# Transformer block with convolution, attention and two mixture-of-experts layers

A Trainium2 kernel in raw Bass, and a series of changes to it. Each change is traced through the code, then its result is given.

The kernel runs one block as five instruction streams: `sp` loads weights, `pool` and `dve` do elementwise work, `act` evaluates activation functions and `pe` does the matmuls. Weight blocks pass through a `ring` of six slots, and matmul results through eight `psum` banks. In each mixture-of-experts layer a loop of `PAIRS` trips handles two experts at a time: a selection matrix gathers their tokens, `products` multiplies by the gate, up and down weights, and a scatter adds the result into `hT`. Named semaphores order the streams against each other, with the expert loops' waits written as counts in the pair number `n`; some semaphores receive one increment at the start, so that their waits count from 1.

## The inputs

The reference program's inputs, by name, type and shape:

~~~text
x: float32 [1, 512, 1024]
c: float32 [1, 1024]
ctx: float32 [1, 256, 1024]
c_ctx: float32 [1024]
w_mod: float32 [1, 1024, 6144]
b_mod: float32 [1, 6144]
norm1_g: float32 [1, 1024]
norm2_g: float32 [1, 1024]
final_g: float32 [1024]
conv_w_pw1: float32 [1, 1024, 2048]
conv_b_pw1: float32 [1, 2048]
conv_w_dw: float32 [1, 31, 1024]
conv_b_dw: float32 [1, 1024]
conv_ln_g: float32 [1, 1024]
conv_ln_b: float32 [1, 1024]
conv_w_pw2: float32 [1, 1024, 1024]
conv_b_pw2: float32 [1, 1024]
dn_w_in: float32 [0, 1024, 4128]
dn_conv_w: float32 [0, 5, 3072]
dn_a_log: float32 [0, 2, 8]
dn_dt_bias: float32 [0, 2, 8]
dn_norm_g: float32 [0, 128]
dn_w_o: float32 [0, 1024, 1024]
mlp_w1: float32 [1, 1024, 4096]
mlp_w2: float32 [1, 4096, 1024]
c_2: float32 [1, 1024]
ctx_2: float32 [1, 256, 1024]
c_ctx_2: float32 [1024]
ada_w_2: float32 [2, 1024, 6144]
ada_b_2: float32 [2, 6144]
norm_mix_2: float32 [2, 1024]
norm_ffn_2: float32 [2, 1024]
attn_w_in_2: float32 [1, 1024, 2560]
attn_q_norm_2: float32 [1, 64]
attn_k_norm_2: float32 [1, 64]
lam_q1_2: float32 [1, 64]
lam_k1_2: float32 [1, 64]
lam_q2_2: float32 [1, 64]
lam_k2_2: float32 [1, 64]
attn_subln_2: float32 [1, 128]
attn_w_out_2: float32 [1, 1024, 1024]
conv_w_in_2: float32 [1, 1024, 3072]
conv_w_2: float32 [1, 3, 1024]
conv_w_out_2: float32 [1, 1024, 1024]
router_w_2: float32 [2, 1024, 16]
moe_w_gate_2: float32 [2, 16, 1024, 1024]
moe_w_up_2: float32 [2, 16, 1024, 1024]
moe_w_down_2: float32 [2, 16, 1024, 1024]
~~~

## The kernel

This version passes the check below. Parts that the changes do not touch are left out, as marked.

~~~python
from contextlib import ExitStack
import numpy as np
import concourse.bass as bass
from concourse import mybir
F32 = mybir.dt.float32
ALU = mybir.AluOpType
ACT = mybir.ActivationFunctionType
AX = mybir.AxisListType
P = 128
D = 1024
DT = D // P
N = 512
NT = N // P
NC = 256
CT = NC // P
NK = N + NC
SEGS = 8
SEG = 64
TAPS = 31
PAD = TAPS // 2
SEGP = SEG + 2 * PAD
HEADS = 6
HD = 64
QKW = HEADS * 2 * HD
E = 16
CAP = 2 * N // E
PAIRS = E // 2
EPS = 1e-6
N_VEC = 25
LAM_INIT = 0.2
RING = 6
BLK = DT * N
COL = {}
# ... lines 34 to 42 left out
VEC_ROWS = [128, 123, 128, 128, 40]
KCOL = {}
# ... lines 45 to 49 left out
KW = _at
def constants():
    k = np.zeros((P, KW), np.float32)
    def put(name, a):
        at, w = KCOL[name]
        k[:, at:at + w] = a
# ... lines 56 to 78 left out
def block_kernel(nc, A, out):
    def blk(w, r0, c0):
        return w[r0:r0 + D, c0:c0 + N].rearrange("(k p) n -> p k n", p=P)
# ... lines 82 to 85 left out
    def tiles(engines):
        t0 = len(tile_by)
        tile_by.extend(engines)
        return t0
    def add(src, release, slot=None):
        n = len(stream)
        stream.append((src, n % RING if slot is None else slot))
        owner_release.append(release)
        return n
    def add_mod(rnd):
        return [add(blk(mods[rnd // 3], 0, (rnd % 3) * 2048 + q * N), ("mod_row", rnd + 1)) for q in range(4)]
    T_X = tiles(["dve"] * 8)
    T_V = tiles(["dve"] * 2)
    B_MOD = {0: add_mod(0)}
    T_PW1 = tiles(["act"] * 16)
    B_PW1 = {}
    def add_pw1(b):
        last = T_PW1 + 8 * b + 8
        B_PW1[b] = (add(blk(A["conv_w_pw1"][0], 0, D + b * N), ("tile_done", last - 1)),
                    add(blk(A["conv_w_pw1"][0], 0, b * N), ("tile_done", last)))
# ... lines 106 to 121 left out
    T_C = tiles(["dve"] * 8)
    B_IN = []
    units = []
    IN_ORDER = [[("q", i) for i in range(4)],
# ... lines 126 to 140 left out
    B_CS = add(blk(A["dft_n"], 0, 0), ("tile_done", T_F2 + 2), 5)
    T_WO = tiles(["dve"] * 8)
    B_WO = [add(blk(A["attn_w_out_2"][0], 0, b * N), ("tile_done", T_WO + 4 * b + 4), 4 + b) for b in range(2)]
    FIRST = len(stream)
    assert FIRST % RING == 0
    T_O = {}
    order_o = []
    T_R, T_H = {}, {}
    def add_route(layer):
        logits_t = tiles(["dve"])
        T_H[layer] = tiles(["dve"] * 8)
        turns = tiles(["dve"] * 3)
        T_R[layer] = [logits_t, turns, turns + 1, turns + 2]
# ... lines 154 to 162 left out
    T_OO = tiles(["dve"] * 8)
# ... lines 164 to 166 left out
    T_OUT = tiles(["dve"] * 8)
    SECOND = len(stream)
    MOE_BLOCKS = 12 * PAIRS
# ... lines 170 to 173 left out
    MOE_LOADS = {}
# ... lines 175 to 188 left out
    with ExitStack() as ctx:
        def sb(name, shape, dt=F32):
            return ctx.enter_context(nc.sbuf_tensor(name, shape, dt))
        S = {}
        def sem(name):
            S[name] = ctx.enter_context(nc.semaphore(name))
            return S[name]
        psum = ctx.enter_context(nc.psum_tensor("psum", [P, 8, 512], F32))
        STAT, MISC = 6, 7
# ... lines 198 to 201 left out
        K = sb("K", [P, KW])
# ... lines 203 to 225 left out
        def const(name):
            at, w = KCOL[name]
            return K[:, at:at + w]
        ident, cos, sin = const("ident"), const("cos"), const("sin")
        def slot_ap(slot):
            return ring[:, slot * BLK:(slot + 1) * BLK].rearrange("p (k n) -> p k n", k=DT)
        def carve(base, at, *shape):
            n = int(np.prod(shape))
            v = base[:, at:at + n]
            if len(shape) == 2:
                v = v.rearrange("p (a b) -> p a b", a=shape[0])
            if len(shape) == 3:
                v = v.rearrange("p (a b c) -> p a b c", a=shape[0], b=shape[1])
            return v
# ... lines 240 to 277 left out
        for name in (
# ... lines 279 to 287 left out
            "soft_exp", "aff_ready", "pos_ready", "acc_zero",
            "sel_ready", "gsel_ready", "gathered", "xs_act", "xs_dve", "gselT_done", "gselT_sb",
            "gate_done", "up_done", "down_done", "sil_ready", "a_ready", "aT_done", "aT_act", "aT_dve",
            "y_act", "y_dve", "scattered", "acc_added",
        ):
            sem(name)
        FREE = {"act": S["act_free"], "dve": S["dve_free"]}
        def emptied(t0):
            return lambda j: (FREE[tile_free[t0 + j][0]], tile_free[t0 + j][1])
        def arrived(eng, n):
            slot, value = landed_at[n]
            eng.wait_ge(landed[slot], value)
            return slot_ap(stream[n][1])
        NORM1, LN, NORM2, FINAL, CTXN, MIX0, FFN0, MIX1, FFN1 = range(9)
        BIASED = {NORM1: 0, LN: 1, NORM2: 2, CTXN: 3, MIX0: 4, FFN0: 5, MIX1: 6, FFN1: 7}
        block = ctx.enter_context(nc.Block())
        @block.sync
        def _(sp):
            def load(n):
                src, slot = stream[n]
                if prev_of[n] is not None:
                    name, value = owner_release[prev_of[n]]
                    sp.wait_ge(S[name], value)
                sp.dma_start(slot_ap(slot), src).then_inc(landed[slot], 16)
            def load_experts(layer):
                for s in range(RING):
                    own = [n for n in range(FIRST if layer == 0 else SECOND) if stream[n][1] == s][-1]
                    name, value = owner_release[own]
                    sp.wait_ge(S[name], value)
                if layer == 0:
                    sp.wait_ge(S["pv_done"], HEADS)
                s0 = 0 if layer == 0 else SECOND % RING
                gate, up, down = (A[f"moe_w_{x}_2"][layer].rearrange("e (k p) n -> e p k n", p=P)
                                  for x in ("gate", "up", "down"))
                with sp.Fori(0, PAIRS) as i:
                    n = i + PAIRS * layer
                    plan = [(gate, 0, "up_done", 2 * n + 1), (gate, 1, "down_done", 2 * n),
                            (up, 0, "down_done", 2 * n + 1), (up, 1, "gate_done", 2 * n + 1),
                            (down, 0, "gate_done", 2 * n + 2), (down, 1, "up_done", 2 * n + 2)]
                    for m, (w, half, name, value) in enumerate(plan):
                        sp.wait_ge(S[name], value)
                        for e in range(2):
                            slot = (s0 + 2 * m + e) % RING
                            src = w[bass.ds(2 * i + e, 1), :, :, half * N:(half + 1) * N]
                            sp.dma_start(slot_ap(slot), src.rearrange("e p k n -> p (e k) n"))\
                                .then_inc(landed[slot], 16)
            for n in range(FIRST):
                load(n)
            load_experts(0)
            for n in range(FIRST, SECOND):
                if prev_of[n] is not None and n < FIRST + RING:
                    sp.wait_ge(S["down_done"], 2 * PAIRS + 1)
                    src, slot = stream[n]
                    sp.dma_start(slot_ap(slot), src).then_inc(landed[slot], 16)
                else:
                    load(n)
            load_experts(1)
            for t in range(NT):
                sp.wait_ge(*emptied(T_OUT)(2 * t + 1))
                sp.dma_start(out[0, t * P:(t + 1) * P, :], out_tok[:, t, :]).then_inc(S["stored"], 16)
            sp.wait_ge(S["stored"], 16 * NT)
        @block.gpsimd
        def _(pool):
            link_n = [0]
            def link(ins):
                link_n[0] += 1
                ins.then_inc(S["pool_link"], 1)
                pool.wait_ge(S["pool_link"], link_n[0])
# ... lines 356 to 373 left out
            def make_gain(n, v, part, g):
                if made:
                    pool.wait_ge(S["gains"], made[-1])
                link(pool.tensor_scalar(gain1[:, :], modv[:, v, part:part + 8], 1.0, None, ALU.add))
                made.append(len(made) + 1)
                pool.tensor_tensor(gain[:, n, :], gain1[:, :], vecT[:, COL[g[0]] + g[1]:COL[g[0]] + g[1] + 8],
                                   ALU.mult).then_inc(S["gains"], 1)
            def glu(j):
                pool.wait_ge(*emptied(T_PW1 + 2 * j)(1))
                if j == 0:
                    pool.wait_ge(S["pads_zero"], 5)
                pool.tensor_tensor(upad[:, j, :, PAD:PAD + SEG],
                                   glu_a[:, j % 2, :].rearrange("p (s w) -> p s w", s=SEGS),
                                   glu_s[:, j % 2, :].rearrange("p (s w) -> p s w", s=SEGS),
                                   ALU.mult).then_inc(S["u_ready"], 1)
# ... lines 389 to 413 left out
        def _(act):
            S_ = S
# ... lines 416 to 418 left out
            def rows(dst, src):
                nonlocal n_vec
                act.dma_start(dst, src).then_inc(S_["vec_in"], 16)
                n_vec += 1
# ... lines 423 to 450 left out
            def link(ins):
                link_n[0] += 1
                ins.then_inc(S["act_link"], 1)
                act.wait_ge(S["act_link"], link_n[0])
            def squares(n, src, ready, width=N):
                for j in range(DT):
                    g = DT * n + j
                    act.wait_ge(*ready(j))
                    if g >= 2:
                        act.wait_ge(S["sq_used"], g - 1)
                    act.activation(sq[:, g % 2, 0:width], src[:, j, :], ACT.Square).then_inc(S["sq_ready"], 1)
            def root(n, width=N):
                act.wait_ge(S["sq_used"], DT * n + DT)
                if n:
                    act.wait_ge(S["scaled"], DT * n)
                act.activation(rms[:, 0:width], psum[:, STAT, 0:width], ACT.Sqrt, bias=eps[:, 0:1])\
                    .then_inc(S["rms_ready"], 1)
            def shift(n, dst, bias, func=ACT.Identity):
                for j in range(DT):
                    act.wait_ge(S["scaled"], DT * n + j + 1)
                    act.activation(dst[:, j, :], dst[:, j, :], func, bias=bias[:, j:j + 1]).then_inc(S["h_ready"], 1)
            def mod_row(rnd):
                act.wait_ge(S["mod_row"], rnd + 1)
                act.activation(mod_rows[:, :], psum[:, MISC, :], ACT.Copy).then_inc(S["mod_row_sb"], 1)
            def mod_turned(rnd):
                act.wait_ge(S["mod_turned"], rnd + 1)
                if rnd:
                    act.wait_ge(S["mod_ready"], rnd)
                picks = [[0], [1, 2], [1]][rnd // 3]
                view = psum[:, MISC, :].rearrange("p (j q c) -> p q j c", j=4, q=4)
                for m, c in enumerate(picks):
                    act.activation(mod_raw[:, m, :].rearrange("p (q j) -> p q j", q=4), view[:, :, :, c], ACT.Copy)\
                        .then_inc(S["mod_raw_ready" if m == len(picks) - 1 else "act_link"], 1)
                    if m < len(picks) - 1:
                        link_n[0] += 1
                        act.wait_ge(S["act_link"], link_n[0])
            act.sem_inc(S["y_act"], 1)
            act.wait_ge(FREE["dve"], T_V + 2)
            act.wait_ge(S["pads_zero"], 5)
            act.activation(cpad[:, :, 0:3], vecT[:, 0:24].rearrange("p (i k) -> p k i", i=3), ACT.Silu)\
                .then_inc(S["c_silu"], 1)
            squares(NORM1, xT, emptied(T_X))
            root(NORM1)
            mod_row(0)
            mod_turned(0)
            act.wait_ge(S["mod_ready"], 1)
            shift(NORM1, hT, modv[:, 0, 0:8])
            def pw1(j):
                for m, dst in enumerate((glu_s, glu_a)):
                    t = T_PW1 + 2 * j + m
                    act.wait_ge(S["tile_done"], t + 1)
                    if j >= 2:
                        act.wait_ge(S["u_ready"], j - 1)
                    col = COL["b_pw1"] + (8 if m == 0 else 0) + j
                    act.activation(dst[:, j % 2, :], psum[:, t % 6, :], ACT.Sigmoid if m == 0 else ACT.Identity,
                                   bias=vecT[:, col:col + 1]).then_inc(FREE["act"], 1)
            for j in range(4):
                pw1(j)
            mod_row(1)
            pw1(4)
            mod_turned(1)
            for j in range(5, 8):
                pw1(j)
            for rnd in range(2, 7):
                mod_row(rnd)
                mod_turned(rnd)
# ... lines 517 to 561 left out
            def unit_root(u):
                w = NC if units[u][0] == "c" else N
                act.wait_ge(S["qk_stat"], u + 1)
                if u:
                    act.wait_ge(S["qk_normed"], u)
                act.activation(rms[:, 0:w], psum[:, STAT, 0:w], ACT.Sqrt, bias=eps[:, 0:1]).then_inc(S["qk_rms"], 1)
# ... lines 568 to 593 left out
            def head_out(h):
                act.wait_ge(S["pv_done"], h + 1)
                if h:
                    act.wait_ge(S["o_ready"], h)
                act.activation(o_sb, psum[:, STAT, :], ACT.Copy).then_inc(S["o_in"], 1)
                act.activation(sq[:, 0, :], psum[:, STAT, :], ACT.Square).then_inc(S["o_in"], 1)
                act.wait_ge(S["o_stat"], h + 1)
                act.activation(rms[:, :], psum[:, MISC, :], ACT.Sqrt, bias=eps[:, 0:1]).then_inc(S["o_rms"], 1)
            for it in range(4 * HEADS + 1):
                if it < 4 * HEADS:
                    if it >= 2:
                        act.wait_ge(S["attn_ready"], it - 1)
                    for m in range(2):
                        act.wait_ge(S["neg_max"], it + 1)
                        act.activation(prob[:, 2 * (it % 2) + m, :],
                                       psum[:, 2 * m:2 * m + 2, :].rearrange("p a b -> p (a b)")[:, 0:NK], ACT.Exp,
                                       bias=small[:, 2 + m:3 + m],
                                       accum_out=small[:, 4 + 2 * (it % 2) + m:5 + 2 * (it % 2) + m])\
                            .then_inc(S["probs"], 1)
                if it:
                    turn_in(it - 1)
                    if it % 4 == 0:
                        head_out(it // 4 - 1)
            squares(FFN0, xT, emptied(T_WO))
            root(FFN0)
            shift(FFN0, hT, modv[:, 1, 24:32])
            def softmax(layer):
                act.wait_ge(*emptied(T_R[layer][1])(0))
                act.activation(aff[:, :, :], logits[:, :, :], ACT.Exp).then_inc(S["soft_exp"], 1)
            def experts(layer):
                with act.Fori(0, PAIRS) as i:
                    n = i + PAIRS * layer
                    act.wait_ge(S["gathered"], 2 * n + 1)
                    act.activation(xsT[:, 0:4, :], psum[:, 6, :].rearrange("p (a b) -> p a b", a=4), ACT.Copy)\
                        .then_inc(S["xs_act"], 1)
                    act.wait_ge(S["gate_done"], 2 * n + 1)
                    act.wait_ge(S["a_ready"], 2 * n + 1)
                    act.activation(sil[:, 0, :], psum[:, 0, :], ACT.Silu).then_inc(S["sil_ready"], 1)
                    act.wait_ge(S["gselT_done"], n + 2)
                    act.activation(gselT, psum[:, 6, :], ACT.Copy).then_inc(S["gselT_sb"], 1)
                    act.wait_ge(S["gate_done"], 2 * n + 2)
                    act.activation(sil[:, 1, :], psum[:, 1, :], ACT.Silu).then_inc(S["sil_ready"], 1)
                    act.wait_ge(S["aT_done"], 2 * n + 1)
                    act.activation(aeT[:, 0:4, :], psum[:, 6, :].rearrange("p (a b) -> p a b", a=4), ACT.Copy)\
                        .then_inc(S["aT_act"], 1)
                    act.wait_ge(S["down_done"], 2 * n + 2)
                    act.activation(y_sb[:, 0:N], psum[:, 4, :], ACT.Copy).then_inc(S["y_act"], 1)
            softmax(0)
            experts(0)
            squares(MIX1, xT, lambda j: (S["x_moe"], j + 1))
            root(MIX1)
            act.wait_ge(S["mod_ready"], 9)
            shift(MIX1, hT, modv[:, 3, 0:8])
            for j in range(DT):
                t = T_O[j]
                act.wait_ge(S["tile_done"], t + 1)
                if j >= 2:
                    act.wait_ge(*emptied(T_O[j - 2] + 1)(0))
                act.activation(cg[:, j % 2, :], psum[:, t % 6, :], ACT.Copy).then_inc(FREE["act"], 1)
            squares(FFN1, xT, emptied(T_OO))
            root(FFN1)
            shift(FFN1, hT, modv[:, 3, 24:32])
            softmax(1)
            experts(1)
        @block.tensor
        def _(pe):
            def begin(t):
                if t >= 6:
                    e, v = tile_free[t - 6]
                    pe.wait_ge(FREE[e], v)
                return psum[:, t % 6, :]
            def dense(t, w, col, src, kts, width=N, start=True, stop=True, ready=None):
                bank = psum[:, t % 6, :]
                for k in range(kts):
                    if ready is not None:
                        pe.wait_ge(*(ready(k) if callable(ready) else (S[ready[0]], ready[1] + k + 1)))
                    ins = pe.matmul(bank[:, 0:width], w[:, k, col:col + P], src(k), start=start and k == 0,
                                    stop=stop and k == kts - 1)
                return ins
            def turn_tile(t, parts, ready=None):
                bank = begin(t)
                if ready is not None:
                    pe.wait_ge(*ready)
                for m, (src, p) in enumerate(parts):
                    w = src.shape[-1]
                    ins = pe.transpose(bank[0:w, m * P:m * P + p], src, ident[0:p, 0:p])
                ins.then_inc(S["tile_done"], 1)
            def norm_stat(n, width=N):
                if n:
                    pe.wait_ge(S["rms_ready"], n)
                for j in range(DT):
                    g = DT * n + j
                    pe.wait_ge(S["sq_ready"], g + 1)
                    ins = pe.matmul(psum[:, STAT, 0:width], const("ones_d"), sq[:, g % 2, 0:width], start=j == 0,
                                    stop=j == DT - 1)
                    ins.then_inc(S["sq_used"], 1)
            def mod_gemv(rnd):
                ws = [arrived(pe, n) for n in B_MOD[rnd]]
                if rnd == 0:
                    pe.wait_ge(S["c_silu"], 1)
                else:
                    pe.wait_ge(S["mod_raw_ready"], rnd)
                for k in range(DT):
                    for q in range(4):
                        ins = pe.matmul(psum[32 * q:32 * q + 32, MISC, :], cpad[:, k, :], ws[q][:, k, :],
                                        start=k == 0, stop=k == DT - 1, skip_group_check=True)
                ins.then_inc(S["mod_row"], 1)
            def mod_turn(rnd):
                pe.wait_ge(S["mod_row_sb"], rnd + 1)
                for j in range(4):
                    ins = pe.transpose(psum[:, MISC, j * P:(j + 1) * P], mod_rows[:, j * P:(j + 1) * P], ident)
                ins.then_inc(S["mod_turned"], 1)
            for name in ("up_done", "down_done", "gselT_done"):
                pe.sem_inc(S[name], 1)
            pe.wait_ge(S["const_in"], 16)
            pe.wait_ge(S["x_in"], 16)
            for j in range(DT):
                turn_tile(T_X + j, [(x_tok[:, t, j * P:(j + 1) * P], P) for t in range(NT)])
            pe.wait_ge(S["vec_in"], 16 * N_VEC)
            turn_tile(T_V, [(vec_rows[0:VEC_ROWS[g], g, :], VEC_ROWS[g]) for g in range(4)])
            turn_tile(T_V + 1, [(vec_rows[0:VEC_ROWS[4], 4, :], VEC_ROWS[4])])
            norm_stat(NORM1)
            mod_gemv(0)
            mod_turn(0)
            def pw1(j):
                ws = B_PW1[j // 4]
                for m in range(2):
                    t = T_PW1 + 2 * j + m
                    begin(t)
                    w = arrived(pe, ws[m])
                    dense(t, w, (j % 4) * P, lambda k: hT[:, k, :], DT,
                          ready=("h_ready", 0) if j == 0 and m == 0 else None).then_inc(S["tile_done"], 1)
            for j in range(4):
                pw1(j)
            mod_gemv(1)
            pw1(4)
            mod_turn(1)
            for j in range(5, 8):
                pw1(j)
            for rnd in range(2, 7):
                mod_gemv(rnd)
                mod_turn(rnd)
            pe.wait_ge(S["rms_ready"], 1)
# ... lines 737 to 853 left out
            def attn_turn(it):
                pe.wait_ge(S["attn_ready"], it + 1)
                if it:
                    pe.wait_ge(S["aT_sb"], 2 * it)
                for k in range(6):
                    ins = pe.transpose(psum[:, 4 + k // 4, (k % 4) * P:(k % 4 + 1) * P],
                                       attn[:, it % 2, k * P:(k + 1) * P], ident)
                ins.then_inc(S["attn_turned"], 1)
# ... lines 862 to 869 left out
            def head_stat(h):
                pe.wait_ge(S["o_in"], 2 * h + 2)
                if h:
                    pe.wait_ge(S["o_rms"], h)
                pe.matmul(psum[:, MISC, :], const("ones_v"), sq[:, 0, :], start=True, stop=True)\
                    .then_inc(S["o_stat"], 1)
# ... lines 876 to 894 left out
            def route(layer):
                n = FFN0 if layer == 0 else FFN1
                t = T_R[layer][0]
                begin(t)
                for k in range(DT):
                    pe.wait_ge(S["h_ready"], 8 * BIASED[n] + k + 1)
                    ins = pe.matmul(psum[0:E, t % 6, :], rw[:, layer, k, :], hT[:, k, :], start=k == 0, stop=k == DT - 1)
                ins.then_inc(S["tile_done"], 1)
                for m in range(8):
                    tt, half = divmod(m, 2)
                    turn_tile(T_H[layer] + m, [(hT[:, 4 * half + j, tt * P:(tt + 1) * P], P) for j in range(4)])
                t = T_R[layer][1] - 1
                pe.wait_ge(FREE["dve"], tile_free[T_R[layer][0]][1])
                begin(t + 1)
                for m in range(NT):
                    ins = pe.transpose(psum[:, (t + 1) % 6, m * E:(m + 1) * E], lgT[:, m * P:(m + 1) * P],
                                       ident[0:E, 0:E])
                ins.then_inc(S["tile_done"], 1)
                pe.wait_ge(S["aff_ready"], layer + 1)
                begin(t + 2)
                for m in range(NT):
                    ins = pe.transpose(psum[0:E, (t + 2) % 6, m * P:(m + 1) * P], aff[:, m, :], ident)
                ins.then_inc(S["tile_done"], 1)
                pe.wait_ge(S["pos_ready"], layer + 1)
                begin(t + 3)
                for m in range(NT):
                    ins = pe.transpose(psum[:, (t + 3) % 6, m * E:(m + 1) * E], left[:, m * P:(m + 1) * P],
                                       ident[0:E, 0:E])
                ins.then_inc(S["tile_done"], 1)
            def experts(layer):
                s0 = 0 if layer == 0 else SECOND % RING
                t = T_R[layer][3]
                for e in ("act", "dve"):
                    pe.wait_ge(FREE[e], [v for x, v in tile_free[:t + 1] if x == e][-1])
                with pe.Fori(0, PAIRS) as i:
                    n = i + PAIRS * layer
                    def pair(m):
                        got = []
                        for e in range(2):
                            slot = (s0 + 2 * m + e) % RING
                            before = MOE_LOADS[layer][slot]
                            pe.wait_ge(landed[slot], 32 * i + 16 * (before + (2 * m + e) // RING + 1))
                            got.append(slot_ap(slot))
                        return got
                    def products(bank, m, src, name):
                        wa, wb = pair(m)
                        for k in range(DT):
                            for e, w in enumerate((wa, wb)):
                                ins = pe.matmul(psum[64 * e:64 * e + 64, bank, :], src[:, k, 64 * e:64 * e + 64],
                                                w[:, k, :], start=k == 0, stop=k == DT - 1, skip_group_check=True)
                        ins.then_inc(S[name], 1)
                    pe.wait_ge(S["sel_ready"], n + 1)
                    pe.wait_ge(S["acc_added"], 8 * n + 1)
                    for fj in range(DT):
                        for tt in range(NT):
                            ins = pe.matmul(psum[:, 6 + fj // 4, (fj % 4) * P:(fj % 4 + 1) * P],
                                            h_tok[:, tt, fj * P:(fj + 1) * P],
                                            sel[:, tt, :, :].rearrange("p a b -> p (a b)"),
                                            start=tt == 0, stop=tt == NT - 1)
                        if fj % 4 == 3:
                            ins.then_inc(S["gathered"], 1)
                    pe.wait_ge(S["xs_act"], n + 1)
                    pe.wait_ge(S["xs_dve"], n + 1)
                    pe.wait_ge(S["a_ready"], 2 * n + 1)
                    products(0, 0, xsT, "gate_done")
                    pe.wait_ge(S["gsel_ready"], n + 1)
                    for tt in range(NT):
                        ins = pe.transpose(psum[:, 6, tt * P:(tt + 1) * P],
                                           gsel[:, tt, :, :].rearrange("p a b -> p (a b)"), ident)
                    ins.then_inc(S["gselT_done"], 1)
                    products(1, 1, xsT, "gate_done")
                    products(2, 2, xsT, "up_done")
                    products(3, 3, xsT, "up_done")
                    pe.wait_ge(S["gselT_sb"], n + 1)
                    for half in range(2):
                        pe.wait_ge(S["a_ready"], 2 * n + 2 + half)
                        for j in range(4):
                            ins = pe.transpose(psum[:, 6 + half, j * P:(j + 1) * P],
                                               act_e[:, half, j * P:(j + 1) * P], ident)
                        ins.then_inc(S["aT_done"], 1)
                    pe.wait_ge(S["aT_act"], n + 1)
                    pe.wait_ge(S["aT_dve"], n + 1)
                    pe.wait_ge(S["y_act"], n + 1)
                    pe.wait_ge(S["y_dve"], n + 1)
                    products(4, 4, aeT, "down_done")
                    products(5, 5, aeT, "down_done")
                    pe.wait_ge(S["y_act"], n + 2)
                    for fj in range(DT):
                        if fj >= 2:
                            pe.wait_ge(S["acc_added"], 8 * n + fj)
                        if fj == 4:
                            pe.wait_ge(S["y_dve"], n + 2)
                        pe.matmul(psum[:, 6 + fj % 2, :], y_sb[:, fj * P:(fj + 1) * P], gselT, start=True, stop=True)\
                            .then_inc(S["scattered"], 1)
            route(0)
            experts(0)
            norm_stat(MIX1)
            oo = FIRST
            def mixed_at(k):
                return emptied(T_O[k] + 2)(0)
            for j in range(DT):
                for m in range(3):
                    t = T_O[j] + m
                    begin(t)
                    w = arrived(pe, oo + 3 * (j // 4) + m)
                    dense(t, w, (j % 4) * P, lambda k: hT[:, k, :], DT,
                          ready=("h_ready", 8 * BIASED[MIX1]) if (j, m) == (0, 0) else None)\
                        .then_inc(S["tile_done"], 1)
            for j in range(DT):
                t = T_OO + j
                begin(t)
                w = arrived(pe, oo + 6 + j // 4)
                dense(t, w, (j % 4) * P, lambda k: mixed[:, k, :], DT,
                      ready=mixed_at if j == 0 else None).then_inc(S["tile_done"], 1)
            norm_stat(FFN1)
            route(1)
            experts(1)
            for m in range(8):
                tt, half = divmod(m, 2)
                turn_tile(T_OUT + m, [(xT[:, 4 * half + j, tt * P:(tt + 1) * P], P) for j in range(4)],
                          ready=(S["x_moe"], 16))
        @block.vector
        def _(dve):
            link_n = [0]
            def link(ins):
                link_n[0] += 1
                ins.then_inc(S["dve_link"], 1)
                dve.wait_ge(S["dve_link"], link_n[0])
            def scale(n, src, dst, gains, width=N):
                if n:
                    dve.wait_ge(S["scaled"], DT * n)
                dve.wait_ge(S["rms_ready"], n + 1)
                link(dve.reciprocal(rstd[:, 0:width], rms[:, 0:width]))
                for j in range(DT):
                    ins = dve.scalar_tensor_tensor(out=dst[:, j, :], in0=src[:, j, :], scalar=gains[:, j:j + 1],
                                                   in1=rstd[:, 0:width], op0=ALU.mult, op1=ALU.mult)
                    ins.then_inc(S["scaled"], 1)
            def vec(name, off=0):
                return vecT[:, COL[name] + off:COL[name] + off + 8]
            def add_to_x(t, g, j):
                dve.wait_ge(S["tile_done"], t + 1)
                dve.scalar_tensor_tensor(out=xT[:, j, :], in0=psum[:, t % 6, :], scalar=g[:, j:j + 1],
                                         in1=xT[:, j, :], op0=ALU.mult, op1=ALU.add).then_inc(FREE["dve"], 1)
            for name in ("a_ready", "y_dve", "acc_added"):
                dve.sem_inc(S[name], 1)
            for j in range(DT):
                dve.wait_ge(S["tile_done"], T_X + j + 1)
                dve.tensor_copy(xT[:, j, :], psum[:, (T_X + j) % 6, :]).then_inc(FREE["dve"], 1)
            dve.wait_ge(S["tile_done"], T_V + 1)
            for g in range(4):
                w = VEC_ROWS[g]
                ins = dve.tensor_copy(vecT[:, g * P:g * P + w], psum[:, T_V % 6, g * P:g * P + w])
                if g < 3:
                    link(ins)
            ins.then_inc(FREE["dve"], 1)
            dve.wait_ge(S["tile_done"], T_V + 2)
            dve.tensor_copy(vecT[:, 4 * P:4 * P + VEC_ROWS[4]], psum[:, (T_V + 1) % 6, 0:VEC_ROWS[4]])\
                .then_inc(FREE["dve"], 1)
            dve.wait_ge(FREE["dve"], T_V + 2)
            dve.tensor_scalar(gqk[:, 0:1], vecT[:, COL["q_g"]:COL["q_g"] + 1], HD ** -0.5, None, ALU.mult)
            dve.tensor_copy(gqk[:, 1:2], vecT[:, COL["k_g"]:COL["k_g"] + 1])
            link(dve.tensor_scalar(gqk[:, 2:3], vecT[:, COL["subln"]:COL["subln"] + 1], 1.0 - LAM_INIT, None, ALU.mult))
            dve.wait_ge(S["small_in"], 16 * 6)
            for m in range(2):
                dve.tensor_tensor_reduce(out=lam_pr[:, :], in0=lam_in[:, 2 * m, :], in1=lam_in[:, 2 * m + 1, :],
                                         scale=1.0, scalar=0.0, op0=ALU.mult, op1=ALU.add,
                                         accum_out=lam[:, m:m + 1]).then_inc(S["lam_sum"], 1)
                dve.wait_ge(S["lam_sum"], m + 1)
            dve.wait_ge(S["gains"], 1)
            scale(NORM1, xT, hT, gain[:, 0, :])
            for j in range(DT):
                dve.wait_ge(S["u_ready"], j + 1)
                acc = cv[:, j, :].rearrange("p (s w) -> p s w", s=SEGS)
                for k in range(TAPS):
# ... lines 1069 to 1167 left out
            def head_norm(h):
                dve.wait_ge(S["o_rms"], h + 1)
                link(dve.reciprocal(rstd[:, :], rms[:, :]))
                dve.scalar_tensor_tensor(out=hT[:, h, :], in0=o_sb, scalar=gqk[:, 2:3], in1=rstd[:, :], op0=ALU.mult,
                                         op1=ALU.mult).then_inc(S["o_ready"], 1)
                dve.wait_ge(S["o_ready"], h + 1)
# ... lines 1174 to 1186 left out
                def wide(ap):
                    return ap.unsqueeze(2).to_broadcast([P, NT, E])
# ... lines 1189 to 1197 left out
                ps = psum[:, (t + 1) % 6, 0:NT * E].rearrange("p (a b) -> p a b", a=NT)
                link(dve.tensor_reduce(small[:, 16:20], ps, AX.X, ALU.max))
                dve.tensor_tensor(lt, ps, wide(small[:, 16:20]), ALU.subtract).then_inc(FREE["dve"], 1)
                dve.wait_ge(S["soft_exp"], layer + 1)
                link(dve.tensor_reduce(small[:, 20:24], aff[:, :, :], AX.X, ALU.add))
                link(dve.reciprocal(small[:, 24:28], small[:, 20:24]))
                dve.tensor_tensor(aff[:, :, :], aff[:, :, :], wide(small[:, 24:28]), ALU.mult)\
                    .then_inc(S["aff_ready"], 1)
                dve.wait_ge(S["tile_done"], t + 3)
                dve.tensor_copy(left[:, :], psum[0:E, (t + 2) % 6, :]).then_inc(FREE["dve"], 1)
                dve.wait_ge(FREE["dve"], tile_free[t + 2][1])
                for r in range(CAP // 8):
                    link(dve.max(top8[:, :], left[:, :]))
                    link(dve.match_replace(left[:, :], top8[:, :], left[:, :], -1.0))
                link(dve.tensor_scalar(affT[:, :], left[:, :], 0.0, None, ALU.is_lt))
                link(dve.tensor_tensor_scan(lgT[:, :], one[0:E, :].to_broadcast([E, N]), affT[:, :], 0.0, ALU.mult,
                                            ALU.add))
                dve.tensor_tensor(left[:, :], lgT[:, :], affT[:, :], ALU.mult).then_inc(S["pos_ready"], 1)
                dve.wait_ge(S["tile_done"], t + 4)
                dve.tensor_copy(pos[:, :, :], psum[:, (t + 3) % 6, 0:NT * E].rearrange("p (a b) -> p a b", a=NT))\
                    .then_inc(FREE["dve"], 1)
                dve.wait_ge(FREE["dve"], tile_free[t + 3][1])
                dve.wait_ge(S["acc_zero"], layer + 1)
            def experts(layer):
                iota = const("iota").unsqueeze(1).unsqueeze(1).to_broadcast([P, NT, 2, CAP])
                def each(src, i):
                    return src[:, :, bass.ds(2 * i, 2)].unsqueeze(3).to_broadcast([P, NT, 2, CAP])
                with dve.Fori(0, PAIRS) as i:
                    n = i + PAIRS * layer
                    dve.wait_ge(S["gselT_done"], n + 1)
                    dve.tensor_tensor(sel, iota, each(pos, i), ALU.is_equal).then_inc(S["sel_ready"], 1)
                    dve.wait_ge(S["sel_ready"], n + 1)
                    dve.tensor_tensor(gsel, sel, each(aff, i), ALU.mult).then_inc(S["gsel_ready"], 1)
                    dve.wait_ge(S["gathered"], 2 * n + 2)
                    dve.tensor_copy(xsT[:, 4:8, :], psum[:, 7, :].rearrange("p (a b) -> p a b", a=4))\
                        .then_inc(S["xs_dve"], 1)
                    for half in range(2):
                        dve.wait_ge(S["up_done"], 2 * n + 2 + half)
                        dve.wait_ge(S["sil_ready"], 2 * n + 1 + half)
                        dve.tensor_tensor(act_e[:, half, :], psum[:, 2 + half, :], sil[:, half, :], ALU.mult)\
                            .then_inc(S["a_ready"], 1)
                    dve.wait_ge(S["aT_done"], 2 * n + 2)
                    dve.tensor_copy(aeT[:, 4:8, :], psum[:, 7, :].rearrange("p (a b) -> p a b", a=4))\
                        .then_inc(S["aT_dve"], 1)
                    dve.wait_ge(S["down_done"], 2 * n + 3)
                    dve.tensor_copy(y_sb[:, N:D], psum[:, 5, :]).then_inc(S["y_dve"], 1)
                    for fj in range(DT):
                        dve.wait_ge(S["scattered"], 8 * n + fj + 1)
                        dve.tensor_tensor(hT[:, fj, :], hT[:, fj, :], psum[:, 6 + fj % 2, :], ALU.add)\
                            .then_inc(S["acc_added"], 1)
                v = 1 if layer == 0 else 3
                dve.wait_ge(S["acc_added"], 8 * PAIRS * (layer + 1) + 1)
                for j in range(DT):
                    dve.scalar_tensor_tensor(out=xT[:, j, :], in0=hT[:, j, :], scalar=modv[:, v, 40 + j:41 + j],
                                             in1=xT[:, j, :], op0=ALU.mult, op1=ALU.add).then_inc(S["x_moe"], 1)
                dve.wait_ge(S["x_moe"], 8 * layer + 8)
            route_all(0)
            experts(0)
            scale(MIX1, xT, hT, gain[:, 5, :])
            dve.memset(zpad[:, 0:1], 0.0)
            link(dve.memset(zpad[:, N + 1:N + 2], 0.0))
            for j in range(DT):
                t = T_O[j]
                dve.wait_ge(S["tile_done"], t + 2)
                dve.wait_ge(FREE["act"], tile_free[t][1])
                dve.tensor_tensor(zpad[:, 1:N + 1], psum[:, (t + 1) % 6, :], cg[:, j % 2, :], ALU.mult)\
                    .then_inc(FREE["dve"], 1)
                dve.wait_ge(FREE["dve"], tile_free[t + 1][1])
                for k in range(3):
                    w = vecT[:, COL["w_conv3"] + 8 * k + j:COL["w_conv3"] + 8 * k + j + 1]
                    if k == 0:
                        link(dve.tensor_scalar(zc, zpad[:, 0:N], w, None, ALU.mult))
                    else:
                        link(dve.scalar_tensor_tensor(out=zc, in0=zpad[:, k:k + N], scalar=w, in1=zc, op0=ALU.mult,
                                                      op1=ALU.add))
                dve.wait_ge(S["tile_done"], t + 3)
                dve.tensor_tensor(mixed[:, j, :], psum[:, (t + 2) % 6, :], zc, ALU.mult).then_inc(FREE["dve"], 1)
            for j in range(DT):
                add_to_x(T_OO + j, modv[:, 3, 16:24], j)
            scale(FFN1, xT, hT, gain[:, 6, :])
            route_all(1)
# ... lines 1279 to 1284 left out
_INS = ["x", "c", "w_mod", "b_mod", "norm1_g", "norm2_g", "final_g", "conv_w_pw1", "conv_b_pw1", "conv_w_dw",
# ... lines 1286 to 1289 left out
def kernel(**inputs):
# ... lines 1291 to 1297 left out
    for name, a in given.items():
        arrays[f"in_{name}_dram"] = a
        aps[name] = nc.dram_tensor(f"in_{name}_dram", a.shape, mybir.dt.from_np(a.dtype), kind="ExternalInput").ap()
    out = nc.dram_tensor("out_0_dram", (1, N, D), F32, kind="ExternalOutput").ap()
# ... lines 1302 to 1305 left out
~~~

## The check

Each version is built for the chip and then run in the instruction-level simulator with its race detector on. The run must end, and the outputs must be finite and agree with the reference within bounds. A version can fail by a data race (a PSUM bank conflict among them), a semaphore race, a deadlock, NaN or inf, wrong values, a read of memory that it has not written, or a refusal by the build. The simulator fills memory that was never written with NaN and refuses most reads of bytes that still belong to an earlier tile.

## Change 1, to the kernel above

~~~diff
--- before.py
+++ after.py
@@ -944,7 +944,7 @@
                                                 w[:, k, :], start=k == 0, stop=k == DT - 1, skip_group_check=True)
                         ins.then_inc(S[name], 1)
                     pe.wait_ge(S["sel_ready"], n + 1)
-                    pe.wait_ge(S["acc_added"], 8 * n + 1)
+                    pe.wait_ge(S["acc_added"], 8 * n)
                     for fj in range(DT):
                         for tt in range(NT):
                             ins = pe.matmul(psum[:, 6 + fj // 4, (fj % 4) * P:(fj % 4 + 1) * P],
@@ -955,7 +955,7 @@
                             ins.then_inc(S["gathered"], 1)
                     pe.wait_ge(S["xs_act"], n + 1)
                     pe.wait_ge(S["xs_dve"], n + 1)
-                    pe.wait_ge(S["a_ready"], 2 * n + 1)
+                    pe.wait_ge(S["a_ready"], 2 * n)
                     products(0, 0, xsT, "gate_done")
                     pe.wait_ge(S["gsel_ready"], n + 1)
                     for tt in range(NT):
~~~

The change lowers two waits of the tensor engine's `experts` loop by one, `acc_added` to `8 * n` and `a_ready` to `2 * n`. Two things are to be checked: whether the gather writes `psum` bank 7 only after the previous pair's last add into `hT` has read it, and whether `products` overwrites banks 0 and 1 only after the previous pair's `sil` activations have read them.

`acc_added` starts at 1 and gains 8 a pair. `8 * n` covers seven adds of the previous pair, including bank 6's last read at `fj` 6; the add at `fj` 7, which reads bank 7, is outside it. The line above, `pe.wait_ge(S["sel_ready"], n + 1)`, waits for this pair's `sel` comparison, queued behind that add. The PSUM page of the Trainium skill calls VectorE's queue strict FIFO and says that an engine instruction's update fires on completion. Once the comparison has completed, the add ahead of it has read bank 7.

`a_ready` starts at 1 and gains 2 a pair, so `2 * n` covers half 0 only, and with it `sil[:, 0, :]` and bank 0. In the previous pair, however, the tensor engine passed `pe.wait_ge(S["a_ready"], 2 * n + 2 + half)` with `half` 1, which there means `2 * n + 1`. That needs both multiplies, and the second waits for `sil_ready` at `2 * n`. Banks 0 and 1 have both been read. At `n` 0 the initial increments alone met the old values.

Verdict: it passes the check.

Result: the version passed the check.

## Change 2, on top of change 1

~~~diff
--- before.py
+++ after.py
@@ -321,9 +321,9 @@
                                   for x in ("gate", "up", "down"))
                 with sp.Fori(0, PAIRS) as i:
                     n = i + PAIRS * layer
-                    plan = [(gate, 0, "up_done", 2 * n + 1), (gate, 1, "down_done", 2 * n),
+                    plan = [(gate, 0, "up_done", 2 * n), (gate, 1, "down_done", 2 * n),
                             (up, 0, "down_done", 2 * n + 1), (up, 1, "gate_done", 2 * n + 1),
-                            (down, 0, "gate_done", 2 * n + 2), (down, 1, "up_done", 2 * n + 2)]
+                            (down, 0, "gate_done", 2 * n + 2), (down, 1, "up_done", 2 * n + 1)]
                     for m, (w, half, name, value) in enumerate(plan):
                         sp.wait_ge(S[name], value)
                         for e in range(2):
@@ -484,7 +484,6 @@
                     if m < len(picks) - 1:
                         link_n[0] += 1
                         act.wait_ge(S["act_link"], link_n[0])
-            act.sem_inc(S["y_act"], 1)
             act.wait_ge(FREE["dve"], T_V + 2)
             act.wait_ge(S["pads_zero"], 5)
             act.activation(cpad[:, :, 0:3], vecT[:, 0:24].rearrange("p (i k) -> p k i", i=3), ACT.Silu)\
@@ -627,9 +626,9 @@
                     act.activation(xsT[:, 0:4, :], psum[:, 6, :].rearrange("p (a b) -> p a b", a=4), ACT.Copy)\
                         .then_inc(S["xs_act"], 1)
                     act.wait_ge(S["gate_done"], 2 * n + 1)
-                    act.wait_ge(S["a_ready"], 2 * n + 1)
+                    act.wait_ge(S["a_ready"], 2 * n)
                     act.activation(sil[:, 0, :], psum[:, 0, :], ACT.Silu).then_inc(S["sil_ready"], 1)
-                    act.wait_ge(S["gselT_done"], n + 2)
+                    act.wait_ge(S["gselT_done"], n + 1)
                     act.activation(gselT, psum[:, 6, :], ACT.Copy).then_inc(S["gselT_sb"], 1)
                     act.wait_ge(S["gate_done"], 2 * n + 2)
                     act.activation(sil[:, 1, :], psum[:, 1, :], ACT.Silu).then_inc(S["sil_ready"], 1)
@@ -703,8 +702,6 @@
                 for j in range(4):
                     ins = pe.transpose(psum[:, MISC, j * P:(j + 1) * P], mod_rows[:, j * P:(j + 1) * P], ident)
                 ins.then_inc(S["mod_turned"], 1)
-            for name in ("up_done", "down_done", "gselT_done"):
-                pe.sem_inc(S[name], 1)
             pe.wait_ge(S["const_in"], 16)
             pe.wait_ge(S["x_in"], 16)
             for j in range(DT):
@@ -926,6 +923,8 @@
                 t = T_R[layer][3]
                 for e in ("act", "dve"):
                     pe.wait_ge(FREE[e], [v for x, v in tile_free[:t + 1] if x == e][-1])
+                if layer == 0:
+                    pe.sem_inc(S["down_done"], 1)
                 with pe.Fori(0, PAIRS) as i:
                     n = i + PAIRS * layer
                     def pair(m):
@@ -967,23 +966,23 @@
                     products(3, 3, xsT, "up_done")
                     pe.wait_ge(S["gselT_sb"], n + 1)
                     for half in range(2):
-                        pe.wait_ge(S["a_ready"], 2 * n + 2 + half)
+                        pe.wait_ge(S["a_ready"], 2 * n + 1 + half)
                         for j in range(4):
                             ins = pe.transpose(psum[:, 6 + half, j * P:(j + 1) * P],
                                                act_e[:, half, j * P:(j + 1) * P], ident)
                         ins.then_inc(S["aT_done"], 1)
                     pe.wait_ge(S["aT_act"], n + 1)
                     pe.wait_ge(S["aT_dve"], n + 1)
-                    pe.wait_ge(S["y_act"], n + 1)
-                    pe.wait_ge(S["y_dve"], n + 1)
+                    pe.wait_ge(S["y_act"], n)
+                    pe.wait_ge(S["y_dve"], n)
                     products(4, 4, aeT, "down_done")
                     products(5, 5, aeT, "down_done")
-                    pe.wait_ge(S["y_act"], n + 2)
+                    pe.wait_ge(S["y_act"], n + 1)
                     for fj in range(DT):
                         if fj >= 2:
-                            pe.wait_ge(S["acc_added"], 8 * n + fj)
+                            pe.wait_ge(S["acc_added"], 8 * n + fj - 1)
                         if fj == 4:
-                            pe.wait_ge(S["y_dve"], n + 2)
+                            pe.wait_ge(S["y_dve"], n + 1)
                         pe.matmul(psum[:, 6 + fj % 2, :], y_sb[:, fj * P:(fj + 1) * P], gselT, start=True, stop=True)\
                             .then_inc(S["scattered"], 1)
             route(0)
@@ -1035,8 +1034,6 @@
                 dve.wait_ge(S["tile_done"], t + 1)
                 dve.scalar_tensor_tensor(out=xT[:, j, :], in0=psum[:, t % 6, :], scalar=g[:, j:j + 1],
                                          in1=xT[:, j, :], op0=ALU.mult, op1=ALU.add).then_inc(FREE["dve"], 1)
-            for name in ("a_ready", "y_dve", "acc_added"):
-                dve.sem_inc(S[name], 1)
             for j in range(DT):
                 dve.wait_ge(S["tile_done"], T_X + j + 1)
                 dve.tensor_copy(xT[:, j, :], psum[:, (T_X + j) % 6, :]).then_inc(FREE["dve"], 1)
@@ -1224,7 +1221,7 @@
                     return src[:, :, bass.ds(2 * i, 2)].unsqueeze(3).to_broadcast([P, NT, 2, CAP])
                 with dve.Fori(0, PAIRS) as i:
                     n = i + PAIRS * layer
-                    dve.wait_ge(S["gselT_done"], n + 1)
+                    dve.wait_ge(S["gselT_done"], n)
                     dve.tensor_tensor(sel, iota, each(pos, i), ALU.is_equal).then_inc(S["sel_ready"], 1)
                     dve.wait_ge(S["sel_ready"], n + 1)
                     dve.tensor_tensor(gsel, sel, each(aff, i), ALU.mult).then_inc(S["gsel_ready"], 1)
@@ -1232,7 +1229,7 @@
                     dve.tensor_copy(xsT[:, 4:8, :], psum[:, 7, :].rearrange("p (a b) -> p a b", a=4))\
                         .then_inc(S["xs_dve"], 1)
                     for half in range(2):
-                        dve.wait_ge(S["up_done"], 2 * n + 2 + half)
+                        dve.wait_ge(S["up_done"], 2 * n + 1 + half)
                         dve.wait_ge(S["sil_ready"], 2 * n + 1 + half)
                         dve.tensor_tensor(act_e[:, half, :], psum[:, 2 + half, :], sil[:, half, :], ALU.mult)\
                             .then_inc(S["a_ready"], 1)
@@ -1246,7 +1243,7 @@
                         dve.tensor_tensor(hT[:, fj, :], hT[:, fj, :], psum[:, 6 + fj % 2, :], ALU.add)\
                             .then_inc(S["acc_added"], 1)
                 v = 1 if layer == 0 else 3
-                dve.wait_ge(S["acc_added"], 8 * PAIRS * (layer + 1) + 1)
+                dve.wait_ge(S["acc_added"], 8 * PAIRS * (layer + 1))
                 for j in range(DT):
                     dve.scalar_tensor_tensor(out=xT[:, j, :], in0=hT[:, j, :], scalar=modv[:, v, 40 + j:41 + j],
                                              in1=xT[:, j, :], op0=ALU.mult, op1=ALU.add).then_inc(S["x_moe"], 1)
~~~

The change drops the initial increments of six semaphores, lowers most of their waits by one, and moves the `down_done` increment into the layer-0 `experts`. Two things are to be checked: whether each wait on those six, changed or kept, still covers the work its reader or writer needs, and whether the moved `down_done` increment can always be reached while `load_experts` waits for it.

Each dropped increment was worth one, and each changed wait falls by one, so it now counts finished work. For example, `up_done` reaches `2 * n` when pair `n - 1` ends `products(3, 3, xsT, "up_done")`, the last reader of the slots that `(gate, 0, "up_done", 2 * n)` refills. Two waits keep their values: `pe.wait_ge(S["acc_added"], 8 * n)` and `pe.wait_ge(S["a_ready"], 2 * n)`. Against counts lower by one they ask for all eight adds and both halves of pair `n - 1`. Those are fed by matmuls already issued, so both waits are stricter and still reachable.

`down_done` keeps exactly one extra increment, so its unchanged waits mean the same counts. `load_experts` first needs it in pair 0, at `(up, 0, "down_done", 2 * n + 1)`. The tensor engine raises it after `route(0)`, which multiplies by `rw`, and before the pair loop, where `pair(m)` first reads expert blocks. Loads below `FIRST` were queued before `load_experts(0)`. Nothing ahead of the increment waits for the load that it releases.

Verdict: it passes the check.

Result: the version passed the check.

## Change 3, on top of change 1

~~~diff
--- before.py
+++ after.py
@@ -955,7 +955,7 @@
                             ins.then_inc(S["gathered"], 1)
                     pe.wait_ge(S["xs_act"], n + 1)
                     pe.wait_ge(S["xs_dve"], n + 1)
-                    pe.wait_ge(S["a_ready"], 2 * n)
+                    pe.wait_ge(S["a_ready"], 2 * n + 1)
                     products(0, 0, xsT, "gate_done")
                     pe.wait_ge(S["gsel_ready"], n + 1)
                     for tt in range(NT):
~~~

The change puts the wait on `a_ready` before `products(0, 0, xsT, "gate_done")` back to `2 * n + 1`, and leaves the gather's wait on `acc_added` at `8 * n`. Two things are to be checked: whether `a_ready` reaches `2 * n + 1` without needing work the tensor engine issues after that wait, and whether `sel_ready` and `acc_added` together order the gather's write of `psum` bank 7 after its last read.

`a_ready` holds 1 from `for name in ("a_ready", "y_dve", "acc_added"):` and gains 2 a pair, so pair `n - 1` leaves it at `2 * n + 1`. Those two increments come from the `act_e` multiplies, fed by products of pair `n - 1`. The tensor engine even waited for the same value there, at `pe.wait_ge(S["a_ready"], 2 * n + 2 + half)` with `half` 1. At `n` 0 the initial increment alone is enough. Nothing issued after the restored wait is needed.

In pair `n - 1` bank 7 is read only by the vector engine: the copies into `xsT[:, 4:8, :]` and `aeT[:, 4:8, :]`, then the adds at odd `fj`. `acc_added` at `8 * n` is the initial 1, eight adds for each pair before that one and seven adds of that pair, so only the add at `fj` 7 is left. `sel_ready` at `n + 1` comes from pair `n`'s `ALU.is_equal` instruction, queued behind that add. The Trainium skill's PSUM page gives VectorE a strict FIFO queue and completion-time updates, so that add's read is over before the gather begins.

Verdict: it passes the check.

Result: the version passed the check.

## Change 4, to the kernel above

~~~diff
--- before.py
+++ after.py
@@ -1224,7 +1224,7 @@
                     return src[:, :, bass.ds(2 * i, 2)].unsqueeze(3).to_broadcast([P, NT, 2, CAP])
                 with dve.Fori(0, PAIRS) as i:
                     n = i + PAIRS * layer
-                    dve.wait_ge(S["gselT_done"], n + 1)
+                    dve.wait_ge(S["gselT_done"], n)
                     dve.tensor_tensor(sel, iota, each(pos, i), ALU.is_equal).then_inc(S["sel_ready"], 1)
                     dve.wait_ge(S["sel_ready"], n + 1)
                     dve.tensor_tensor(gsel, sel, each(aff, i), ALU.mult).then_inc(S["gsel_ready"], 1)
~~~

The change lowers the vector engine's wait on `gselT_done` at the top of its `experts` loop from `n + 1` to `n`. Two things are to be checked: whether the previous pair's gather matmuls have finished reading `sel` before it is rewritten, and whether the previous pair's transposes of `gsel` are ordered before the multiply that overwrites it, given the loop's other waits such as `scattered`.

The gather issues 8 times 4 matmuls that read `sel`, and the last one raises `gathered` to its final value for the pair. In pair `n - 1` the vector engine passes `dve.wait_ge(S["gathered"], 2 * n + 2)`, which there means `2 * n`, before it copies bank 7. The TensorE page of the Trainium skill says that matmuls complete in program order, so all 32 reads have ended. The rewrite of `sel` stands later in the same vector stream.

`gselT_done` holds 1 from the start and gains 1 a pair, so `n` covers the transposes only through pair `n - 2`. In pair `n - 1`, though, `act` copies `gselT` only after that pair's transposes, and `pe.wait_ge(S["gselT_sb"], n + 1)` holds the tensor engine until that copy is done. The scatter matmuls follow that wait, and the add at `fj` 7 needs `scattered` at `8 * n`. The vector engine therefore reaches pair `n` only after the four transposes have read `gsel`. At `n` 0 there is no earlier pair to protect.

Verdict: it passes the check.

Result: the version passed the check.
